# A change to a kernel

A Trainium2 kernel in raw Bass. Each change is traced through the code before it is run; then its result is given, and at the end why.

## The inputs

From the reference program:

~~~python
D_MODEL = 1024
BATCH = 1
SEQ = 256
DEPTH = 1
MEM_LEN = 256
EPS = 1e-6
M_HEADS = 4
M_DV = D_MODEL // 8
M_DQK = M_DV // 2
M_CONV = 4
M_CHUNK = 64
A_HEADS = 8
A_KV_HEADS = 2
A_DH = 64
WINDOW = 128
A_BLOCK = 128
X_HEADS = 4
X_DH = D_MODEL // X_HEADS
P_HEADS = 8
P_NKEYS = 128
P_EXPERTS = P_NKEYS * P_NKEYS
P_KEY_DIM = 128
P_TOPK = 16
P_TOKEN_BLOCK = 128
IN_SIZES = (M_HEADS * M_DQK, M_HEADS * M_DQK, M_HEADS * M_DV, M_HEADS * M_DV, M_HEADS, M_HEADS,
            A_HEADS * A_DH, A_KV_HEADS * A_DH, A_KV_HEADS * A_DH)
P_IN = sum(IN_SIZES)
MIX_WIDTH = M_HEADS * M_DV + A_HEADS * A_DH
PLE_DIM = 256
GLA_HEADS = 4
GLA_DK = D_MODEL // 8
GLA_DV = D_MODEL // 4
GLA_GATE_RANK = 16
GLA_GATE_TAU = 16.0
GLA_CHUNK = 64
MOBA_HEADS = 8
MOBA_DH = D_MODEL // 8
MOBA_BLOCK = 256
MOBA_TOPK = 3
MOBA_QCHUNK = 32
D_FF = 4 * D_MODEL
N_IN = sum(IN_SPLITS)
_drawn_inputs = setup_inputs
def setup_inputs(seed=0):
    out = dict(first_inputs(seed))
    for name, value in second_inputs(seed + 1).items():
        if name != "x":
            out[name + "_2"] = value
    return out
def setup_inputs(seed=0):
    import zlib
    import numpy as np
    out = dict(_drawn_inputs(seed))
    spreads = {}
    factors = {'g_mix': 3.775,
     'conv_b': 5.956,
     'b_igate': 200.0,
     'g_mhead': 7.543,
     'sinks': 6.415,
     'g_cross': 8.0,
     'g_mem': 8.0,
     'g_ffn': 8.0,
     'w_pq': 3.794,
     'sub_keys1': 3.843,
     'sub_keys2': 3.874,
     'expert_down': 4.24,
     'expert_up': 3.765,
     'g_final': 2.697,
     'norm_mix_2': 3.126,
     'gla_gate_b_2': 7.831,
     'gla_out_norm_2': 7.355,
     'moba_q_norm_2': 8.0,
     'moba_k_norm_2': 8.0,
     'norm_ple_2': 200.0,
     'norm_mlp_2': 8.0,
     'p_2': 6.369,
     'w_ple_gate_2': 8.0,
     'w_ple_2': 6.352}
    for name, (base, spread) in spreads.items():
        noise = np.random.default_rng([zlib.crc32(name.encode()), seed]).standard_normal(out[name].shape)
        drawn = base * np.exp(spread * noise) if base else spread * noise
        out[name] = __import__('jax').numpy.asarray(drawn.astype(out[name].dtype))
    for name, factor in factors.items():
        out[name] = (out[name] * factor).astype(out[name].dtype)
    return out
~~~

## The kernel

This version passes the check below. Parts that the changes do not touch are left out, as marked.

~~~python
from contextlib import ExitStack
import numpy as np
import concourse.bass as bass
from concourse import mybir
F32 = mybir.dt.float32
F32R = mybir.dt.float32r
I32 = mybir.dt.int32
U32 = mybir.dt.uint32
ALU = mybir.AluOpType
ACT = mybir.ActivationFunctionType
AX = mybir.AxisListType.X
EPS = 1e-6
# ... lines 13 to 16 left out
TILES = [("akv", 1, "f"), ("qk", 1, "f"), ("aq", 1, "f"), ("mv", 1, "t"), ("mo", 1, "t"), ("wo1", 2, "t"), ("xq", 2, "f"),
         ("xk", 2, "f"), ("xv", 2, "t"), ("xo", 2, "t"), ("pq", 4, "f"), ("gq", 1, "f"), ("gk", 1, "f"), ("gv", 2, "t"),
# ... lines 19 to 22 left out
for _name, _c, _ in TILES:
    FIRST[_name] = _n
    _n += 1 if _name == "akv" else 2 * _c
LAYERS = [("akv", 0), ("qk", 0), ("aq", 0), ("mv", 0), ("mo", 0), ("xk", 0), ("xk", 1), ("xv", 0), ("wo1", 0),
          ("wo1", 1), ("xv", 1), ("xq", 0), ("xq", 1), ("xo", 0), ("xo", 1), ("pq", 0), ("pq", 1), ("pq", 2),
# ... lines 28 to 39 left out
KIND = {name: kind for name, _, kind in TILES}
# ... lines 41 to 43 left out
    def __init__(self, sem, keys, by=1):
        dict.__init__(self)
        self.sem = sem
# ... lines 47 to 49 left out
def program(nc, A, out):
    ctx = ExitStack()
    with ctx:
        def sb(name, shape, dt=F32):
            return ctx.enter_context(nc.sbuf_tensor(name, shape, dt))
        def count(name, keys, by=1):
            return Count(ctx.enter_context(nc.semaphore(name)), keys, by)
# ... lines 57 to 59 left out
        X = sb("X", [128, 2, 1024])
# ... lines 61 to 73 left out
        ident = sb("ident", [128, 128])
# ... lines 75 to 102 left out
        def col(n):
            used_cols[0] += n
            assert used_cols[0] <= 352
            return st[:, used_cols[0] - n:used_cols[0]]
# ... lines 107 to 139 left out
        XG = pair(Bf[0])
# ... lines 141 to 143 left out
        GF = Bf[2][:, 1024:2048]
# ... lines 145 to 156 left out
        HG = XG
        dump = Bf[2][:, 0:1024]
        HS = [dump, GF]
# ... lines 160 to 190 left out
        LAST_XO, FIRST_PQ = NUM["xo", 1, 1], NUM["pq", 0, 0]
# ... lines 192 to 205 left out
        LEFT = {FIRST_PQ + 7: ("low", NUM["xo", 0, 0]), FIRST_PQ + 1: ("low", NUM["xo", 0, 1]),
                FIRST_PQ + 2: ("low", NUM["xo", 1, 0]), FIRST_PQ + 6: ("used", NUM["xo", 0, 0])}
# ... lines 208 to 218 left out
        norm = {key: (col(2), col(2), col(2)) for key in ("x", "mem", "h1", "x3", "x4")}
        norm.update({("h2", tb): (col(1), col(1), col(1)) for tb in range(2)})
        norm["hm"] = (col(8), col(8), col(8))
        for j in range(4):
            norm["bn", j] = (col(8), col(8), col(8))
            norm["o", j] = (col(2), col(2), col(2))
        den = col(8)
        swm_, sws, swk = ([col(4) for _ in range(4)] for _ in range(3))
# ... lines 227 to 233 stand in the diff
                                            "mem", "gb2", "bqk", "gffn", "gfin", "ggn", "gw2", "pT", "wple")}
        ld = {}
        for i in range(RING):
            ld.update(count(f"ring{i}", RINGED[i::RING], 16))
        ld[NUM["ple", 0, 0]] = at["wple"]
# ... lines 239 to 257 left out
        NORMS = ["x", "mem", "hm", "h1", ("h2", 0), ("h2", 1), ("final", 0), ("final", 1), ("bn", 0)]
        NORMS += [("o", j) for j in range(4)] + [("bn", j) for j in range(1, 4)] + ["x3", "x4"]
        sqs = count("sqs", [n for n in NORMS if n[0] != "bn"])
# ... lines 261 to 265 left out
        const = count("const", ["ident", "all"])
# ... lines 267 to 328 left out
        RES = [("wo1", k, tb) for k in range(2) for tb in range(2)] + [("xo", k, tb) for tb in range(2) for k in range(2)]
        RES += [(n, k, tb) for n in ("wo2", "dn") for k in range(2) for tb in range(2)]
        res = count("res", RES)
# ... lines 332 to 334 left out
        xpt = count("xpt", range(4))
        xgs = count("xgs", range(2))
        qsum = count("qsum", [0])
        scu = count("scu", range(8))
        idx = count("idx", ["best", (0, 0, 0)] + HT)
# ... lines 340 to 347 stand in the diff
        ats = count("ats", [0])
        sas = count("sas", [(n, hp) for n in range(3) for hp in range(2)])
        grg = count("grg", [(k, tb) for k in range(2) for tb in range(2)])
        ons = count("ons", [(tb, hp) for tb in range(2) for hp in range(2)])
        qns = count("qns", [(j, tb) for j in range(4) for tb in range(2)])
# ... lines 353 to 362 left out
        GROUPS = []
# ... lines 364 to 395 left out
        layer_groups("wo1", 0, lambda tb: res["wo1", 0, tb])
        pair_groups("sT", 3, lambda i: swt[i])
        GROUPS += [(("sV", 2), lo_part["att", 2])]
        layer_groups("wo1", 1, lambda tb: res["wo1", 1, tb])
# ... lines 400 to 403 left out
        GROUPS += [{"q": (("xq", p // 2, p % 2), xqs[p // 2, p % 2]), "S": (("XS", p), xex[p]),
                    "T": (("XT", p), xpt[p]), "V": (("XV", p), lo_part["o", p])}[s] for s, p in CROSS]
        GROUPS += [(("xo", 0, 0), res["xo", 0, 0]), (("xo", 1, 0), res["xo", 1, 0])]
        GROUPS += [(("h2T", 0, 0), lo_part["h2", 0, 0]), (("xo", 0, 1), res["xo", 0, 1])]
        GROUPS += [(("h2T", 0, 1), lo_part["h2", 0, 1]), (("xo", 1, 1), res["xo", 1, 1])]
# ... lines 409 to 415 stand in the diff
        GROUPS += [(("ple", tb, h), pws[tb, h]) for tb in range(2) for h in range(2)]
        GROUPS += [(("x2T", 0, k), lo_part["x2", 0, k]) for k in range(2)]
        GROUPS += [(("gv", 0, 0), gvs[0, 0])] + [(("x2T", 1, k), lo_part["x2", 1, k]) for k in range(2)]
        GROUPS += [(("gv", 1, 0), gvs[1, 0])]
        GROUPS += [(("gv", 0, 1), gvs[0, 1]), ("lr", glrs[0]), (("gv", 1, 1), gvs[1, 1])]
# ... lines 421 to 458 left out
        GROUPS += [(("yT", j), lo_part["y", j]) for j in range(2)] + [(("wo2", 0, 0), res["wo2", 0, 0])]
        GROUPS += [(("yT", j), lo_part["y", j]) for j in range(2, 4)] + [(("wo2", 0, 1), res["wo2", 0, 1])]
        layer_groups("wo2", 1, lambda tb: res["wo2", 1, tb])
# ... lines 462 to 464 left out
        for k in range(2):
            layer_groups("dn", k, lambda tb, k=k: res["dn", k, tb])
# ... lines 467 to 470 left out
        FIXED = {("xo", 0, 0): 4, ("xo", 1, 0): 5, ("xo", 0, 1): 6, ("xo", 1, 1): 7}
        for tb in range(2):
# ... lines 473 to 476 left out
        for tb in range(2):
# ... lines 478 to 488 left out
        for tb in range(2):
# ... lines 490 to 492 left out
        for key, freed in GROUPS:
            if key in FIXED:
                b = FIXED[key]
            elif key[0] == "acc":
# ... lines 497 to 572 left out
        for s, p in CROSS:
            if s == "q":
                f_marks("xq", p // 2, p % 2)
            else:
                MARKS += [("X" + s, p)]
        MARKS += [("xo", 0, 0), ("xo", 1, 0), ("h2T", 0, 0), ("low", 25), ("h2T", 0, 1), ("low", 26), ("low", 27),
                  ("pq", 0, 0), ("sc", 0, 0), ("used", 25), ("xo", 0, 1), ("used", 27), ("xo", 1, 1), ("h2T", 1, 0),
                  ("h2T", 1, 1), ("pq", 0, 1)]
        n = NUM["xo", 0, 0]
        assert n == 25
        USED.update({n: ("used", n), n + 1: ("xo", 0, 1), n + 2: ("used", n + 2), n + 3: ("xo", 1, 1),
                     FIRST_PQ: ("pq", 0, 1)})
        for h in range(8):
            for tb in range(2):
                for n in range(8):
                    i = 32 * h + 16 * tb + 2 * n
                    MARKS += [("ex", i), ("ex", i + 1)]
# ... lines 590 to 664 left out
        def ps_of(key):
            return banks[BANK[key][0]]
        block = ctx.enter_context(nc.Block())
        @block.sync
        def _(e):
            for tb in range(2):
                e.dma_start(X[:, tb, :], A["x"][tb * 128:tb * 128 + 128, :]).then_inc(at[f"x{tb}"][0], 16)
            for n in ASKED_FOR:
                name, k, h = HALVES[n]
                if (name, k, h) == ("xv", 0, 0):
                    e.dma_start(PWB[:, :], A["wple"]).then_inc(at["wple"][0], 16)
                    e.dma_start(pT[:, :, :], A["pT"]).then_inc(at["pT"][0], 16)
# ... lines 677 to 688 left out
            for k, tb, o, n in LAST:
                c = slice(k * 512 + o, k * 512 + o + n)
# ... lines 691 to 694 left out
        def _(e):
            e.memset(ident[:, :], 0.0).then_inc(gstep.sem)
# ... lines 697 to 730 left out
            for i in range(256):
# ... lines 732 to 738 left out
                if i == 2:
                    e.wait_ge(*pe["xo", 1, 1])
                if i == 6:
                    e.wait_ge(*pe["pq", 0, 1])
                if i >= NG:
                    e.wait_ge(*pe["ex", i - NG])
# ... lines 745 to 747 left out
            e.wait_ge(*pe["ex", 255])
# ... lines 749 to 752 left out
        def _(e):
# ... lines 754 to 818 left out
            def flip_block(key, name, k, tb):
                ps = bank((key, tb, k))
                e.wait_ge(*res[name, k, tb])
# ... lines 822 to 834 left out
            def flip(key, j, name):
                ps = bank((key, j))
                for tb in range(2):
                    e.wait_ge(*res[name, j // 2, tb])
                    for kk in range(2):
                        o = kk * 256 + tb * 128
                        m = e.transpose(ps[:, o:o + 128], X[:, tb, (2 * j + kk) * 128:(2 * j + kk + 1) * 128], ident[:, :])
                mark(m, (key, j))
            e.wait_ge(*gstep[1])
            for _ in range(22):
                e.matmul(banks[7][:, 0:128], ones[:, :], ones[:, :], start=True, stop=True)
            for j in range(4):
                turn("xT", j, X, [diags[:, 0, :], diags[:, 1, :]], [dg["x", 0], dg["x", 1]])
# ... lines 848 to 866 left out
            for tb in range(2):
                m = e.transpose(ps[:, tb * 128:tb * 128 + 128], avf[:, tb * 128:tb * 128 + 128], ident[:, :])
# ... lines 869 to 873 left out
            for z in range(2):
                m = e.matmul(ps[0:4, z * 256:z * 256 + 256], ident[0:8, 4 * z:4 * z + 4], gfe, start=True, stop=True)
# ... lines 876 to 881 left out
            for tb in range(2):
                for z, src in enumerate((aa, mm_)):
                    m = e.transpose(ps[:, 8 * tb + 4 * z:8 * tb + 4 * z + 4], src[:, tb * 128:tb * 128 + 128],
                                    ident[0:4, 0:4])
            mark(m, "acT")
            for j in range(4):
                ps = bank(("mT", j))
                for tb in range(2):
                    e.wait_ge(*dg["mem", tb])
                    for kk in range(2):
                        o = kk * 256 + tb * 128
                        m = e.transpose(ps[:, o:o + 128], mem[:, tb, (2 * j + kk) * 128:(2 * j + kk + 1) * 128], ident[:, :])
# ... lines 894 to 930 left out
            def head_turns(j):
                for i in (2 * j, 2 * j + 1):
                    ps = bank(("sT", i))
                    e.wait_ge(*swn[i])
                    for c in range(3):
                        m = e.transpose(ps[:, c * 128:c * 128 + 128], swP[i % 4][:, c * 128:c * 128 + 128], ident[:, :])
# ... lines 937 to 952 left out
            for j in range(2):
# ... lines 954 to 957 left out
                if j == 0:
                    e.wait_ge(*hmn[0])
                    for c in range(2):
                        ps = bank(("hmT", c))
                        for cc in range(2):
                            for tb in range(2):
                                m = e.transpose(ps[:, cc * 256 + tb * 128:cc * 256 + tb * 128 + 128],
                                                hm[:, tb, (2 * c + cc) * 128:(2 * c + cc + 1) * 128], ident[:, :])
# ... lines 966 to 980 left out
            for s, p in CROSS:
# ... lines 982 to 992 left out
                if s == "T":
                    ps = bank(("XT", p))
                    e.wait_ge(*xnm[p])
                    for mb in range(2):
                        for tb in range(2):
                            m = e.transpose(ps[:, mb * 256 + tb * 128:mb * 256 + tb * 128 + 128],
                                            xP[p % 3][:, tb * 256 + mb * 128:tb * 256 + mb * 128 + 128], ident[:, :])
# ... lines 1000 to 1012 left out
            for k in range(2):
                t_block("xo", k, 0, 0, oT, ot if k == 0 else None)
                mark(t_block("xo", k, 1, 0, oT, ot if k == 0 else None), ("xo", k, 0))
            def output_terms(k, h, terms):
                n = NUM["xo", k, h]
                e.wait_ge(*lo[n])
                w = [p[:, :].rearrange("p (k n) -> p k n", k=4) for p in PARTS[n]]
                ps = bank(("xo", k, 1)) if (h, terms[0]) == (0, 1) else ps_of(("xo", k, 1))
# ... lines 1021 to 1025 left out
            flip_block("h2T", "xo", 0, 0)
            mark(output_terms(0, 0, [1]), ("low", 25))
            flip_block("h2T", "xo", 1, 0)
# ... lines 1029 to 1050 left out
            e.wait_ge(*at["sk"])
            scores_block(0)
            mark(output_terms(0, 0, [2]), ("used", 25))
            mark(output_terms(0, 1, [0, 2]), ("xo", 0, 1))
            mark(output_terms(1, 0, [0, 2]), ("used", 27))
            mark(output_terms(1, 1, [1, 0, 2]), ("xo", 1, 1))
            def keep_warm(n):
                for _ in range(n):
                    e.matmul(banks[4][:, 0:128], ones[:, :], ones[:, :], start=True, stop=True)
            keep_warm(4)
            for k in range(2):
                flip_block("h2T", "xo", k, 1)
# ... lines 1063 to 1069 left out
            acc = [[bank(("acc", tb, h)) for h in range(2)] for tb in range(2)]
# ... lines 1071 to 1096 left out
            def turn_block(tb, k):
                ps = bank(("x2T", tb, k))
                e.wait_ge(*dg["x2", tb, k])
                for kk in range(4):
                    m = e.transpose(ps[:, kk * 128:kk * 128 + 128], HS[tb][:, (4 * k + kk) * 128:(4 * k + kk + 1) * 128],
                                    ident[:, :])
                mark(m, ("x2T", tb, k))
            for h in range(8):
                for tb in range(2):
                    for n in range(8):
                        for i in (32 * h + 16 * tb + 2 * n, 32 * h + 16 * tb + 2 * n + 1):
                            s = 16 * h + i % 16
                            e.wait_ge(*dgx[i])
                            e.wait_ge(*gath[i])
                            for hf in range(2):
                                m = e.matmul(acc[tb][hf][:, :], diags[:, i % 4, :],
                                             rows[i % NG][:, 1024 + 512 * hf:1536 + 512 * hf], start=(s == 0),
                                             stop=(s == 127))
# ... lines 1115 to 1120 stand in the diff
                            scores(SCORED[h, tb, n])
                        if (h, tb, n) in FEATURES:
                            features(*FEATURES[h, tb, n])
                        if (h, tb, n) == (7, 1, 4):
                            for k in range(2):
# ... lines 1126 to 1144 left out
            for hp in range(2):
                ps = bank(("z", hp))
                if hp == 0:
                    e.wait_ge(*glrs[0])
                    e.wait_ge(*at["gw2"])
# ... lines 1150 to 1169 left out
            for tb in range(2):
# ... lines 1171 to 1173 left out
                for h in range(4):
                    m = e.transpose(ps[:, h * 128:h * 128 + 128],
                                    klT[:, h * 256 + tb * 128:h * 256 + tb * 128 + 128], ident[:, :])
# ... lines 1177 to 1199 left out
            def turn_heads(j):
                for tb in range(2):
                    e.wait_ge(*qns[j, tb])
                for hp in range(2):
                    ps = bank(("bT", j, hp))
                    for c in range(2):
                        for tb in range(2):
                            h = 2 * hp + c
                            m = e.transpose(ps[:, c * 256 + tb * 128:c * 256 + tb * 128 + 128],
                                            QN[:, tb, h * 128:h * 128 + 128], ident[:, :])
# ... lines 1210 to 1242 left out
            for j in range(4):
                ps = bank(("oT2", j))
                for tb in range(2):
                    e.wait_ge(*ons[tb, j // 2])
                    for kk in range(2):
                        o = kk * 256 + tb * 128
                        m = e.transpose(ps[:, o:o + 128], oN[:, tb, (2 * j + kk) * 128:(2 * j + kk + 1) * 128],
                                        ident[:, :])
# ... lines 1251 to 1257 left out
            for h in range(11):
# ... lines 1259 to 1265 left out
                if 2 <= h < 10:
# ... lines 1267 to 1269 left out
                    for j in range(3):
                        m = e.transpose(ps[:, j * 128:j * 128 + 128], moP[p % 3][:, j * 128:j * 128 + 128], ident[:, :])
# ... lines 1272 to 1285 left out
            def turn_branches(j):
                ps = bank(("yT", j))
                for tb in range(2):
                    e.wait_ge(*wbs[j // 2, tb])
                    for kk in range(2):
                        o = kk * 256 + tb * 128
                        m = e.transpose(ps[:, o:o + 128], yg[:, tb, (2 * j + kk) * 128:(2 * j + kk + 1) * 128], ident[:, :])
# ... lines 1293 to 1314 left out
            for k in range(8):
                hf, r = k // 4, k % 4
                if r == 0:
                    pss = [bank(("dn", hf, tb)) for tb in range(2)]
                for h in range(2):
# ... lines 1320 to 1325 left out
                    for tb in range(2):
                        need = {2 * h + j: ulo[2 * r + h, j] for j in range(2)} if hf + tb == 0 else None
# ... lines 1328 to 1330 left out
                        if r == 3 and h == 1:
                            mark(m, ("dn", hf, tb))
# ... lines 1333 to 1340 left out
            for h in range(2):
# ... lines 1342 to 1344 left out
                for i, (_, tb, o, c) in enumerate(LAST[2:]):
# ... lines 1346 to 1354 left out
        def _(e):
# ... lines 1356 to 1385 left out
            def fetch(name, dst, src):
                e.dma_start(dst, src).then_inc(at[name][0], 16)
# ... lines 1388 to 1394 left out
            def sqrt(key):
                e.wait_ge(*var[key])
                v, ss = fin[key[1]][1:3] if key[0] == "final" else norm[key][1::-1]
                e.activation(ss, v, ACT.Sqrt).then_inc(root.sem)
            def square(key, src, *waits):
                for w in waits:
                    e.wait_ge(*w)
                e.activation(junk[:, 0, :], src[:, 0, :], ACT.Square, accum_out=norm[key][0][:, 0:1]).then_inc(sqs.sem)
# ... lines 1403 to 1407 left out
            square("x", X, at["x0"])
            sqrt("x")
            split_to(0)
            e.wait_ge(*at["gains"])
# ... lines 1412 to 1429 left out
            e.wait_ge(*at["thin"])
# ... lines 1431 to 1456 left out
            square("mem", mem, at["mem"])
# ... lines 1458 to 1492 left out
            def head_exps(j):
                e.wait_ge(*swm[j])
                for a in range(2):
                    P = swP[(2 * j + a) % 4]
                    for tb, (c0, c1) in enumerate(((0, 128), (128, 384))):
                        e.activation(P[:, c0:c1], P[:, c0:c1], ACT.Exp, bias=swm_[j][:, 2 * a + tb:2 * a + tb + 1],
                                     accum_out=sws[j][:, 2 * a + tb:2 * a + tb + 1])
# ... lines 1500 to 1509 left out
            for p in range(4):
                for tb in range(2):
                    e.wait_ge(*hnum[p, tb])
                    o = 1536 + 256 * (p % 2) + 128 * tb
                    m = e.activation(Bf[2 if p < 2 else 9][:, o:o + 128], hm[:, tb, p * 128:p * 128 + 128], ACT.Square,
                                     accum_out=norm["hm"][0][:, tb * 4 + p:tb * 4 + p + 1])
            m.then_inc(sqs.sem)
# ... lines 1517 to 1546 left out
            square("h1", X, res["wo1", 1, 0])
            sqrt("h1")
            def cross_exps(h):
                ps, P = ps_of(("XS", h)), xP[h % 3]
                e.wait_ge(*xmx[h])
                for tb in range(2):
                    m = e.activation(P[:, tb * 256:tb * 256 + 256], ps[:, tb * 256:tb * 256 + 256], ACT.Exp,
                                     scale=rs_[:, tb:tb + 1], bias=xmx_[h][:, tb:tb + 1], accum_out=xsm[h][:, tb:tb + 1])
# ... lines 1555 to 1565 left out
            fetch("gfin", GF, A["gfin"].partition_broadcast(128))
# ... lines 1567 to 1574 left out
            def square_block(tb):
                e.wait_ge(*res["xo", 1, tb])
                e.activation(XG[:, tb, :], X[:, tb, :], ACT.Square, accum_out=norm["h2", tb][0]).then_inc(sqs.sem)
# ... lines 1578 to 1605 left out
            def gates_exp(h, tb):
                gj = gw[:, tb, 16 * h:16 * h + 16]
                e.wait_ge(*gsub[h, tb])
                e.activation(gj, gj, ACT.Exp, accum_out=smx[:, 0:1]).then_inc(gexp.sem)
# ... lines 1610 to 1612 left out
            def row_diagonals(i, tb, s):
                e.wait_ge(*coef[i // 2])
                for z in range(2):
                    if i + z >= 4:
                        e.wait_ge(*pe["ex", i + z - 4])
                    e.activation(diags[:, (i + z) % 4, :], ident[:, :], ACT.Copy,
                                 scale=av_[:, tb, s + z:s + z + 1]).then_inc(dgx.sem)
            gates_exp(0, 0)
            e.activation(small[:, 61:62], epsc[:, :], ACT.Gelu)
            row_gelu(0, 0, 0)
            row_diagonals(0, 0, 0)
            e.wait_ge(*pe["pq", 0, 1])
            e.activation(qhT[:, :, 128:256], ps_of(("pq", 0, 1))[:, 0:256].rearrange("p (c t) -> p c t", c=2),
# ... lines 1626 to 1635 stand in the diff
                ps = ps_of(("x2T", tb, k))
                for kk in range(4):
                    m = e.activation(XT[0][:, 4 * k + kk, tb * 128:tb * 128 + 128], ps[:, kk * 128:kk * 128 + 128],
                                     ACT.Copy, scale=gains[:, 4, 4 * k + kk:4 * k + kk + 1])
                m.then_inc(hi_part.sem)
# ... lines 1641 to 1643 left out
            def first_block(n):
# ... lines 1645 to 1649 left out
                if n == 2:
                    sqrt(("final", 0))
# ... lines 1652 to 1654 left out
            for h in range(8):
                for tb in range(2):
                    for n in range(8):
# ... lines 1658 to 1663 left out
                        if (h, tb, n) == (7, 0, 3):
                            split_to(NUM["ple", 0, 0])
                            part(("p", 0), pR[0][:, :, :], pT[:, :, :], at["pT"])
# ... lines 1667 to 1686 left out
            sqrt(("final", 1))
# ... lines 1688 to 1701 left out
            e.wait_ge(*at["gb2"])
# ... lines 1703 to 1734 left out
            def squares(j):
                name, k = BN[j]
                for tb in range(2):
                    e.wait_ge(*pe[name, k, tb])
                    e.activation(SQ[:, tb, :], ps_of((name, k, tb))[:, :], ACT.Square).then_inc(bsq.sem)
# ... lines 1740 to 1759 left out
            e.wait_ge(*at["bqk"])
            turned_heads(0)
            split_to(n + 8)
            for j in range(4):
                tb, hp = j // 2, j % 2
                ps, ss = ps_of(("oN", tb, hp)), norm["o", j][0]
                e.wait_ge(*pe["oN", tb, hp])
                for c in range(2):
                    m = e.activation(klT[:, c * 256:c * 256 + 256], ps[:, c * 256:c * 256 + 256], ACT.Square,
                                     accum_out=ss[:, c:c + 1])
                m.then_inc(sqs.sem)
# ... lines 1771 to 1808 left out
            for h in range(11):
                gated(h)
                if h < 8:
                    P = moP[h % 3]
                    e.wait_ge(*mom_s[h])
                    for tb, (c0, c1) in enumerate(((0, 128), (128, 384))):
                        m = e.activation(P[:, c0:c1], P[:, c0:c1], ACT.Exp, bias=mom[h][:, tb:tb + 1],
                                         accum_out=mos[h][:, tb:tb + 1])
# ... lines 1817 to 1840 left out
            square("x3", X, res["wo2", 1, 0])
            sqrt("x3")
            for k in range(8):
                for h in range(2):
                    c = slice(4 * (k % 2) + 2 * h, 4 * (k % 2) + 2 * h + 2)
# ... lines 1846 to 1863 left out
            square("x4", X, res["dn", 1, 0])
# ... lines 1865 to 1873 left out
        def _(e):
# ... lines 1875 to 1880 left out
            def settle(ins):
                e.wait_ge(*step(ins))
# ... lines 1883 to 1903 left out
            def square(src, acc, dump):
                settle(e.tensor_tensor_reduce(dump, src, src, 1.0, 0.0, ALU.mult, ALU.add, acc))
            def variance(key, n):
                ss, v, q = norm[key]
                e.tensor_scalar(v, ss, 1.0 / n, EPS, ALU.mult, ALU.add).then_inc(var.sem)
# ... lines 1909 to 1911 left out
            def inverse(key):
                ss, v, q = norm[key]
# ... lines 1914 to 1918 left out
                e.tensor_tensor(ss, ss, q, ALU.mult).then_inc(inv.sem)
                e.wait_ge(*inv[key])
            def token_norm(key, src):
                square(src[:, 1, :], norm[key][0][:, 1:2], junk[:, 1, :])
                e.wait_ge(*sqs[key])
# ... lines 1924 to 1926 left out
            def residual(name, k, tb):
                e.wait_ge(*pe[name, k, tb])
                x = X[:, tb, k * 512:k * 512 + 512]
                e.tensor_tensor(x, ps_of((name, k, tb))[:, :], x, ALU.add).then_inc(res.sem)
            e.wait_ge(*at["x1"])
            token_norm("x", X)
            e.wait_ge(*const["ident"])
# ... lines 1934 to 1942 left out
            e.wait_ge(*at["convw"])
            e.wait_ge(*at["convb"])
# ... lines 1945 to 1960 left out
            e.wait_ge(*at["bif"])
            ps = ps_of("gateT")
            e.tensor_scalar(ip, ps[0:4, 0:256], bif[:, 0:1], None, ALU.add)
            e.tensor_scalar(z_, ps[0:4, 256:512], bif[:, 1:2], None, ALU.add).then_inc(gpre.sem)
# ... lines 1965 to 1971 left out
            e.tensor_tensor(mm_, bb, MM, ALU.add).then_inc(gates.sem)
            e.memset(V1[:, :, :, 128:129], 1.0).then_inc(vone.sem)
            split_to(9)
            e.wait_ge(*at["mem"])
# ... lines 1976 to 1980 left out
            e.wait_ge(*at["gmh"])
# ... lines 1982 to 1986 left out
            e.wait_ge(*at["sinks"])
# ... lines 1988 to 1990 left out
            for h in range(4):
# ... lines 1992 to 1994 left out
                e.tensor_tensor(d[:, 0:128], ps[:, 0:128], CT[:, :], ALU.add)
                e.tensor_tensor(d[:, 256:384], ps[:, 128:256], CT[:, :], ALU.add)
# ... lines 1997 to 1999 left out
                e.scalar_tensor_tensor(gbuf[h % 3], ps_of(("S", h))[:, 0:384], 0.125, d, ALU.mult,
                                       ALU.mult).then_inc(gms.sem)
                if h in (0, 1, 3):
                    split_to(12 + h - h // 3)
            def head_max(j):
# ... lines 2005 to 2008 left out
                for a in range(2):
                    P, ps = swP[(2 * j + a) % 4], ps_of(("sS", 2 * j + a))
                    e.tensor_tensor_reduce(P[:, 0:128], ps[:, 0:128], M1[:, 128:256], 0.125, NEG, ALU.add, ALU.max,
                                           mx[:, 2 * a:2 * a + 1])
                    m = e.tensor_tensor_reduce(P[:, 128:384], ps[:, 128:384], M1[:, :], 0.125, NEG, ALU.add, ALU.max,
# ... lines 2014 to 2018 left out
            def head_norm(j):
                sm = sws[j]
                e.wait_ge(*swe[j])
                settle(e.tensor_tensor(sm, sm, swk[j], ALU.add))
# ... lines 2023 to 2028 left out
            def att(j):
                part(("att", j), mixT, slice(4 + j, 5 + j), ps_of(("sV", j))[:, 0:256].unsqueeze(1))
# ... lines 2031 to 2042 left out
            e.wait_ge(*sqs["hm"])
# ... lines 2044 to 2055 left out
            for c in range(2):
                part(("hm", c), mixT, slice(2 * c, 2 * c + 2), half_ps(("hmT", c)))
# ... lines 2058 to 2079 left out
            e.wait_ge(*res["wo1", 1, 1])
            token_norm("h1", X)
# ... lines 2082 to 2112 left out
            part(("o", 0), oT, slice(0, 2), half_ps(("XV", 0)))
            cross_turned(3)
            for p in range(1, 4):
                part(("o", p), oT, slice(2 * p, 2 * p + 2), half_ps(("XV", p)))
            split_to(FIRST_PQ)
            def turned(tb, k):
                e.wait_ge(*hi_part["h2", tb, k])
                ps = ps_of(("h2T", tb, k))
                for kk in range(4):
                    j, c = 4 * k + kk, slice(tb * 128, tb * 128 + 128)
# ... lines 2123 to 2125 left out
            for k in range(2):
                residual("xo", k, 0)
            for k in range(2):
                turned(0, k)
            e.wait_ge(*sqs["h2", 0])
# ... lines 2131 to 2134 left out
            e.tensor_tensor(qhT[:, :, 0:128], y[:, :, 0, :], qhT[:, :, 0:128], ALU.add).then_inc(qsum.sem)
# ... lines 2136 to 2156 left out
            def candidates(h, tb):
# ... lines 2158 to 2164 left out
                s = step(e.tensor_tensor(cand.rearrange("p (a b) -> p a b", a=16),
                                         vt[:, 0, :].unsqueeze(2).to_broadcast([128, 16, 16]),
                                         vt[:, 1, :].unsqueeze(1).to_broadcast([128, 16, 16]), ALU.add))
                yield
                return s
            def experts(h, tb, a, b, bits=4):
# ... lines 2171 to 2188 left out
                s = step(e.tensor_reduce(si[:, :, a:b], eq[:, :, a:b, 0:w], AX, ALU.add))
                yield
                e.wait_ge(*s)
                s = step(e.scalar_tensor_tensor(ei[:, a:b], si[:, 0, a:b], 128.0, si[:, 1, a:b], ALU.mult, ALU.add))
# ... lines 2193 to 2214 left out
            def first_experts():
# ... lines 2216 to 2223 left out
                e.scalar_tensor_tensor(eidx[:, 0, 0:1], it[:, 0, 0:1], 128.0, it[:, 1, 0:1], ALU.mult,
                                       ALU.add).then_inc(idx.sem)
                settle(e.tensor_tensor(cand2[:, 0:64].rearrange("p (a b) -> p a b", a=8),
                                       vts[:, 0, 0:8].unsqueeze(2).to_broadcast([128, 8, 8]),
                                       vts[:, 1, 0:8].unsqueeze(1).to_broadcast([128, 8, 8]), ALU.add))
# ... lines 2229 to 2231 left out
                for _ in experts(0, 0, 1, 8, 3):
# ... lines 2233 to 2235 left out
            def first_sums():
# ... lines 2237 to 2249 left out
                settle(e.tensor_tensor(cand.rearrange("p (a b) -> p a b", a=16),
                                       vts[:, 0, :].unsqueeze(2).to_broadcast([128, 16, 16]),
                                       vts[:, 1, :].unsqueeze(1).to_broadcast([128, 16, 16]), ALU.add))
# ... lines 2253 to 2257 left out
            def scaled(tb):
                e.scalar_tensor_tensor(XG[:, tb, :], X[:, tb, :], norm["h2", tb][0], GB[:, :], ALU.mult,
                                       ALU.mult).then_inc(xgs.sem)
            first_experts()
            residual("xo", 0, 1)
            first_sums()
            residual("xo", 1, 1)
            e.wait_ge(*at["gffn"])
            scaled(0)
            turned(1, 0)
            turned(1, 1)
            first_rest()
            e.wait_ge(*sqs["h2", 1])
            variance(("h2", 1), 1024)
            e.wait_ge(*xgs[0])
# ... lines 2273 to 2290 stand in the diff
                e.tensor_scalar(v[:, 1:2], v[:, 1:2], 1.0 / 1024, EPS, ALU.mult, ALU.add).then_inc(var.sem)
            def final_root(tb):
                _, v, r, q, both = fin[tb]
                e.wait_ge(*root["final", tb])
                settle(e.reciprocal(r, r))
                settle(e.tensor_tensor(q, v, r, ALU.mult))
                settle(e.tensor_tensor(q, q, r, ALU.mult))
                settle(e.tensor_scalar(q, q, -0.5, 1.5, ALU.mult, ALU.add))
                e.tensor_tensor(r, r, q, ALU.mult).then_inc(inv.sem)
                e.wait_ge(*inv["final", tb])
                settle(e.tensor_tensor(both, r[:, 0:1], r[:, 1:2], ALU.mult))
                for k in range(2):
                    c = slice(512 * k, 512 * k + 512)
                    e.tensor_scalar(HS[tb][:, c], HG[:, tb, c], both, None, ALU.mult).then_inc(dg.sem)
            def final_scale(tb):
                e.tensor_scalar(X[:, tb, :], HG[:, tb, :], fin[tb][2][:, 0:1], None, ALU.mult)
            def final_turned(tb, k):
                e.wait_ge(*hi_part["x2", tb, k])
                ps = ps_of(("x2T", tb, k))
                for kk in range(4):
                    j, c = 4 * k + kk, slice(tb * 128, tb * 128 + 128)
                    m = e.scalar_tensor_tensor(XT[1][:, j, c], ps[:, kk * 128:kk * 128 + 128], gains[:, 4, j:j + 1],
                                               XT[0][:, j, c].bitcast(F32), ALU.mult, ALU.subtract)
# ... lines 2314 to 2321 stand in the diff
                if n == 3:
                    final_root(0)
                if n == 4:
                    final_scale(0)
                if n >= 5 and n < 7:
                    final_turned(0, n - 5)
            ahead = rest()
            for h in range(8):
                for tb in range(2):
                    if h + tb > 0:
                        e.wait_ge(*ready[h, tb])
                    for n in range(8):
                        i, s = 32 * h + 16 * tb + 2 * n, 16 * h + 2 * n
                        for z in range(2):
                            R = rows[(i + z) % NG]
                            e.wait_ge(*gath[i + z])
                            m = e.tensor_tensor_reduce(R[:, 0:1024], R[:, 0:1024], XG[:, tb, :], 1.0, 0.0, ALU.mult,
                                                       ALU.add, av_[:, tb, s + z:s + z + 1])
                        m.then_inc(dot.sem)
                        if i == 0:
                            for _ in weights(0, 0):
# ... lines 2343 to 2347 left out
                        if i == 0:
                            for _ in experts(0, 0, 8, 16):
# ... lines 2350 to 2358 left out
                        for _ in range(ops):
# ... lines 2360 to 2362 left out
                        if (h, tb, n) == (7, 0, 4):
                            split_to(NUM["ple", 0, 0])
                            part(("p", 0), pR, slice(0, 2), pT[:, :, :])
                        if (h, tb) == (7, 1):
                            first_block(n)
            n = NUM["gv", 0, 0]
            assert parted[0] == n
            parted[0] += 1
            w = PARTS[n]
# ... lines 2372 to 2378 stand in the diff
            final_root(1)
            split_to(n + 2)
            for k in range(2):
                final_turned(1, k)
            final_scale(1)
            split_to(n + 5)
# ... lines 2385 to 2387 left out
            e.tensor_tensor_scan(lfb, scanm, zb, 0.0, ALU.mult, ALU.add).then_inc(lfs.sem)
            for h in range(2):
                c = slice(h * 512, h * 512 + 512)
# ... lines 2391 to 2409 left out
            def head_norm(j):
                name, k = BN[j]
                ss = norm["bn", j][0]
                for tb in range(2):
                    e.wait_ge(*bsq[j, tb])
                    m = e.tensor_reduce(ss[:, 4 * tb:4 * tb + 4], SQ[:, tb, :].rearrange("p (h d) -> p h d", h=4), AX,
                                        ALU.add)
# ... lines 2417 to 2420 left out
                for tb in range(2):
                    e.tensor_tensor(QN[:, tb, :].rearrange("p (h d) -> p h d", h=4),
                                    ps_of((name, k, tb))[:, :].rearrange("p (h d) -> p h d", h=4),
                                    ss[:, 4 * tb:4 * tb + 4].unsqueeze(2).to_broadcast([128, 4, 128]),
                                    ALU.mult).then_inc(qns.sem)
            e.wait_ge(*at["ggn"])
# ... lines 2427 to 2434 left out
            for n in range(3):
                for hp in range(2):
# ... lines 2437 to 2440 left out
                    else:
                        e.wait_ge(*ets["dec"])
                        e.wait_ge(*sas[n - 1, hp])
                        for c in range(2):
                            h = 2 * hp + c
                            m = e.scalar_tensor_tensor(SA[n][:, h * 256:h * 256 + 256],
                                                       SA[n - 1][:, h * 256:h * 256 + 256],
                                                       dec[:, h * 4 + n:h * 4 + n + 1], ps[:, c * 256:c * 256 + 256],
                                                       ALU.mult, ALU.add)
# ... lines 2450 to 2456 left out
            for j in range(4):
                tb, hp = j // 2, j % 2
                ps = ps_of(("oN", tb, hp))
                e.wait_ge(*sqs["o", j])
# ... lines 2461 to 2474 left out
            for j in range(4):
                part(("oN", j), oT2, slice(2 * j, 2 * j + 2), half_ps(("oT2", j)))
            def gated(i):
                name, k, h = GATED[i]
                if name == "wa" and h:
                    c = slice(k * 512, k * 512 + 512)
# ... lines 2481 to 2486 left out
            for h in range(11):
                if h < 8:
# ... lines 2489 to 2493 left out
                    e.tensor_tensor_reduce(P[:, 0:128], ps[:, 0:128], b[:, 128:256], SC, NEG, ALU.add, ALU.max,
                                           mx[:, 0:1])
                    e.tensor_tensor_reduce(P[:, 128:384], ps[:, 128:384], b, SC, NEG, ALU.add, ALU.max,
# ... lines 2497 to 2507 left out
                if h >= 3 and h % 2 == 0:
                    p = h - 3
                    part(("m", p // 2), mT_, slice(p - 1, p + 1), half_ps(("mV", p // 2)))
            gated(11)
            for k in range(2):
                c = slice(k * 512, k * 512 + 512)
                split_to(NUM["wb", k, 0] + 3)
                if k == 1:
                    for j in range(2):
                        part(("y", j), yR, slice(2 * j, 2 * j + 2), half_ps(("yT", j)))
                for tb in range(2):
# ... lines 2519 to 2522 left out
                    e.tensor_tensor(yg[:, tb, c], yg[:, tb, c], tmp[:, tb, c], ALU.add).then_inc(wbs.sem)
                split_to(NUM["wb", k, 1] + 3)
            for j in range(2, 4):
                part(("y", j), yR, slice(2 * j, 2 * j + 2), half_ps(("yT", j)))
# ... lines 2527 to 2538 left out
            e.wait_ge(*res["wo2", 1, 1])
            token_norm("x3", X)
            settle(e.tensor_tensor(rsq, norm["x3"][0], norm["x3"][0], ALU.mult))
            for k in range(8):
                for h in range(2):
                    c = slice(4 * (k % 2) + 2 * h, 4 * (k % 2) + 2 * h + 2)
                    u = U[k // 2]
                    e.wait_ge(*rlu[k, h])
                    for i in range(2):
                        m = e.tensor_tensor(rel[h][:, i, :], ps_of(("up", k, h, i))[:, 0:256], rel[h][:, i, :], ALU.add)
# ... lines 2549 to 2554 left out
            def down(k, tb):
                e.wait_ge(*pe["dn", k, tb])
                x = X[:, tb, k * 512:k * 512 + 512]
                e.scalar_tensor_tensor(x, ps_of(("dn", k, tb))[:, :], rsq[:, tb:tb + 1], x, ALU.mult,
                                       ALU.add).then_inc(res.sem)
# ... lines 2560 to 2573 left out
            e.wait_ge(*res["dn", 1, 1])
            token_norm("x4", X)
            e.wait_ge(*pws[1, 1])
            for k, tb, o, n in LAST:
                c = slice(k * 512 + o, k * 512 + o + n)
# ... lines 2579 to 2581 left out
                e.tensor_tensor(y, y, X[:, tb, c], ALU.add).then_inc(pgo.sem)
            assert parted[0] == len(HALVES)
def layout(inp):
# ... lines 2585 to 2605 left out
    src = {"qk": w[:, 0:512], "aq": aq, "mv": w[:, 512:1024], "mo": w[:, 1024:1536], "wo1": wo,
           "xq": g["w_xq"][0], "xk": g["w_xk"][0], "xv": g["w_xv"][0], "xo": g["w_xo"][0], "pq": g["w_pq"][0]}
    v = g["w_in_2"][0]
    at = 0
    for name, n in (("gq", 512), ("gk", 512), ("gv", 1024), ("lr", 16), ("gr", 1024), ("bq", 1024), ("bk", 1024),
                    ("bv", 1024), ("ga", 1024), ("gb", 1024)):
        src[name] = v[:, at:at + n]
        at += n
# ... lines 2614 to 2616 left out
    wt = np.stack([t for name, _, kind in TILES for t in halves(src[name], kind)])
    thin = np.concatenate([w[:, 1536:1544], src["lr"]], axis=1)
    return {
# ... lines 2620 to 2625 left out
        "sinks": g["sinks"][0][order], "gmh": g["g_mhead"][0], "gffn": g["g_ffn"][0], "gfin": g["g_final"],
# ... lines 2627 to 2631 left out
        "ex": np.concatenate([g["expert_down"][0], g["expert_up"][0]], axis=1),
# ... lines 2633 to 2645 left out
~~~

## The check

Each version is built for the chip and then run in the instruction-level simulator with its race detector on. The run must end, and the outputs must be finite and agree with the reference within bounds. A version can fail by a data race, a semaphore race, a deadlock, NaN or inf, wrong values, a read of memory that it has not written, or a refusal by the build. The simulator fills memory that was never written with NaN and refuses most reads of bytes that still belong to an earlier tile.

## Change 1, to the kernel above

~~~diff
--- before.py
+++ after.py
@@ -227,7 +227,7 @@
         nsink = col(16)
         rs_, rn_ = col(2), col(2)
         xmx_, xsm = ([col(2) for _ in range(4)] for _ in range(2))
-        fin = [(col(2), col(2), col(2), col(2), col(1)) for _ in range(2)]
+        fin = [(col(3), col(2), col(2), col(2), col(1)) for _ in range(2)]
         mom, mos = ([col(2) for _ in range(8)] for _ in range(2))
         rsq = col(2)
         at = {n: landed(f"c_{n}") for n in ("x0", "x1", "gains", "convw", "convb", "bif", "sinks", "gmh", "sk", "thin",
@@ -340,8 +340,7 @@
         gsub = count("gsub", HT)
         dot = count("dot", range(128))
         coef = count("coef", range(128))
-        h3 = count("h3", [(tb, h) for tb in range(2) for h in range(2)])
-        hgs = count("hgs", range(2))
+        hgs = count("hgs", [(tb, h) for tb in range(2) for h in range(2)])
         lfs = count("lfs", [0, 1])
         gqs = count("gqs", range(2))
         kds = count("kds", ["kd", "kl"])
@@ -409,7 +408,7 @@
         GROUPS += [(("pq", 0, 0), qsum[0]), (("sc", 0, 0), sc_read[0])]
         GROUPS += [(("h2T", 1, k), lo_part["h2", 1, k]) for k in range(2)]
         GROUPS += [(("pq", 0, 1), qhs[0])]
-        GROUPS += [(("acc", tb, h), h3[tb, h]) for tb in range(2) for h in range(2)]
+        GROUPS += [(("acc", tb, h), sqs["final", tb]) for tb in range(2) for h in range(2)]
         GROUPS += [(("sc", 0, 1), scs[0, 1])]
         for h in range(1, 8):
             GROUPS += [(("pq", h), qhs[h]), (("sc", h), scs[h])]
@@ -1115,6 +1114,11 @@
                             mark(m, ("ex", i))
                         if (h, tb, n) == (0, 0, 0):
                             scores_block(1)
+                        if (h, n) == (3, 4):
+                            e.wait_ge(*res["xo", 1, tb])
+                            for hf in range(2):
+                                e.matmul(acc[tb][hf][:, :], ident[:, :], X[:, tb, hf * 512:hf * 512 + 512], start=False,
+                                         stop=False)
                         if (h, tb, n) in PIECES:
                             piece(*PIECES[h, tb, n])
                         if (h, tb, n) in SCORED:
@@ -1626,10 +1630,12 @@
                          ACT.Copy).then_inc(qhs.sem)
             scores_block(1)
             def final_sum(tb):
-                e.wait_ge(*h3[tb, 1])
-                e.activation(dump, X[:, tb, :], ACT.Square, accum_out=fin[tb][0][:, 0:1])
+                e.wait_ge(*pe["ex", 239 + 16 * tb])
+                for h in range(2):
+                    e.activation(dump[:, h * 512:h * 512 + 512], ps_of(("acc", tb, h))[:, :], ACT.Square,
+                                 accum_out=fin[tb][0][:, 2 * h:2 * h + 1])
             def final_gained(tb):
-                e.wait_ge(*hgs[tb])
+                e.wait_ge(*hgs[tb, 1])
                 e.activation(GB[:, :], HG[:, tb, :], ACT.Square, accum_out=fin[tb][0][:, 1:2]).then_inc(sqs.sem)
             def final_turned(tb, k):
                 e.wait_ge(*pe["x2T", tb, k])
@@ -2273,18 +2279,16 @@
             def rest():
                 for g in range(1, 16):
                     yield from topk(g // 2, g % 2)
-            def residual_sum(tb):
+            def gain_sum(tb):
+                e.wait_ge(*at["gfin"])
                 e.wait_ge(*pe["ex", 239 + 16 * tb])
                 for h in range(2):
-                    x = X[:, tb, h * 512:h * 512 + 512]
-                    e.tensor_tensor(x, ps_of(("acc", tb, h))[:, :], x, ALU.add).then_inc(h3.sem)
-            def gain_sum(tb):
-                e.wait_ge(*at["gfin"])
-                e.wait_ge(*h3[tb, 1])
-                e.tensor_tensor(HG[:, tb, :], X[:, tb, :], GF, ALU.mult).then_inc(hgs.sem)
+                    c = slice(h * 512, h * 512 + 512)
+                    e.tensor_tensor(HG[:, tb, c], ps_of(("acc", tb, h))[:, :], GF[:, c], ALU.mult).then_inc(hgs.sem)
             def final_var(tb):
                 ss, v, r, _, _ = fin[tb]
                 e.wait_ge(*sqs["final", tb])
+                settle(e.tensor_tensor(ss[:, 0:1], ss[:, 0:1], ss[:, 2:3], ALU.add))
                 settle(e.tensor_scalar(v[:, 0:1], ss[:, 0:1], 1.0 / 1024, EPS, ALU.mult, ALU.add))
                 settle(e.reciprocal(r[:, 0:1], v[:, 0:1]))
                 settle(e.tensor_tensor(v[:, 1:2], ss[:, 1:2], r[:, 0:1], ALU.mult))
@@ -2314,8 +2318,6 @@
                 m.then_inc(lo_part.sem)
             def first_block(n):
                 if n == 0:
-                    residual_sum(0)
-                if n == 1:
                     gain_sum(0)
                 if n == 2:
                     final_var(0)
@@ -2372,7 +2374,6 @@
             for c, ready_hi, m in ((slice(0, 1024), gv_hi[0], gv_lo), (slice(1024, 2048), hi[n], lo)):
                 e.wait_ge(*ready_hi)
                 e.tensor_tensor(w[1][:, c], loaded(n)[:, c], w[0][:, c].bitcast(F32), ALU.subtract).then_inc(m.sem)
-            residual_sum(1)
             gain_sum(1)
             split_to(n + 1)
             final_var(1)
~~~

### Trace

1. Hunks in order.
 - `fin`: first member grows from `col(2)` to `col(3)`, two more columns of `st`.
 - Counts: `h3` removed; `hgs` gets four keys `(tb, h)`.
 - `GROUPS`: the four `acc` banks are now freed by `sqs["final", tb]`.
 - TensorE: at `(h, n) == (3, 4)`, for each `tb`, two matmuls of `ident` by `X` into `acc[tb][hf]`, neither start nor stop.
 - ScalarE `final_sum`: waits `pe["ex", 239 + 16 * tb]` and squares both acc banks into `dump`, sums in columns 0 and 2. `final_gained` waits `hgs[tb, 1]`.
 - VectorE: `residual_sum` removed; `gain_sum` multiplies the acc banks by `GF` into `HG`; `final_var` adds column 2 to column 0.
 - `first_block` runs `gain_sum(0)` at n=0; `residual_sum(1)` is dropped after the loop.

2. Does `st` still hold the columns? Printed calls: five norms 30, h2 6, hm 24, bn 96, o 24, `den` 8, sw lists 48, `nsink` 16, `rs_`/`rn_` 4, xmx/xsm 16, fin 20, mom/mos 32, `rsq` 2. The sum is 326, against `assert used_cols[0] <= 352`. Further `col` calls may stand in left-out lines, so the total cannot be formed. Nothing printed breaks the limit.

3. Does the identity matmul fall inside an open group? `s = 16 * h + i % 16`. For each tb the start is at s=0 (h=0) and the stop at s=127 (h=7, n=7). At h=3, n=4, both matmuls for s=56 and s=57 have been issued and s=58 follows. With `start=False` the bits set at s=0 make the bank add. Each bank gets X exactly once, because the condition is met once per tb. The output is 512 fp32 columns, one bank. Both operands are float32 in SBUF at partition 0, as in the transposes of X with `ident`.

4. Is X the right value then? `RES` lists xo as (0,0), (1,0), (0,1), (1,1) in (k, tb), so `e.wait_ge(*res["xo", 1, tb])` covers both halves of that tb. The next printed writer of X is `final_scale(0)` at n=4 of (7,1). It follows `pe["ex", 239]`, and matmuls complete in program order, so the TensorE read is over. For tb=1, `pe["ex", 255]` does the same. The wait cannot deadlock: `flip_block` on the same queue already needed those values. `ident` was covered by `dg["x", tb]`, which VectorE raises after its wait on `const["ident"]`.

5. Is the value unchanged? Before, X became acc + X and HG became X times GF. Now acc already holds acc + X, and HG takes it times GF. `final_scale` rebuilds X from HG, so the missing update of X is not read on printed lines. The sum of squares is split over columns 0 and 2. `final_gained` writes column 1, which the third column leaves alone. `final_var` joins 0 and 2 under `settle` before dividing by 1024. Arithmetic holds.

6. Counts. VectorE increments `hgs` twice per `gain_sum`: values 1, 2, then 3, 4. `hgs[0, 1]` is 2 and `hgs[1, 1]` is 4, so ScalarE reads HG only when both halves are written. `sqs` still gets one increment per `("final", tb)`, on the GB activation. The two new squares precede it on the strict FIFO queue of ScalarE. Columns 0 and 2 are therefore covered as column 0 was.

7. Is a bank reused too early? `sqs["final", tb]` follows both ScalarE squares and, through `hgs[tb, 1]`, both VectorE products. It frees the bank later than `h3` did, but safely. A cycle would need those two engines to wait for a later TensorE group first. `gain_sum(0)` needs only `at["gfin"]` and ex 239, and x2T of tb 0 already needs the norm that follows the same increment. For tb=1 the ScalarE order between the loop and `sqrt(("final", 1))` is left out, as is the bank picker; no cycle appears on printed lines.

8. `dump` is `HS[0]`. `final_root(0)` writes it and `turn_block(0, k)` reads it. `final_sum(1)` overwrites it. The removed wait was `h3[1, 1]`, itself behind ex 255. If the tb-0 turns stand in the (7,1,4) branch whose body is left out, they precede matmul 255 on TensorE, and the new direct wait orders them too. HG aliases XG: row 0 was last read by dots at (7,0,7), before ex 239 could complete. Row 1 was last read before ex 255 could complete. `GF` is overwritten by `final_root(1)` only after `gain_sum(1)` and the `sqs` round trip.

9. Who touches the acc banks after ex 239? ScalarE: `e.wait_ge(*pe["ex", 239 + 16 * tb])` then an activation reading `ps_of(("acc", tb, h))`. VectorE: the same wait, then `e.tensor_tensor(HG[:, tb, c], ps_of(("acc", tb, h))[:, :], GF[:, c], ...)`. Both start from one TensorE increment, walk h=0 then h=1, and read all 128 partitions. Is either read ordered after the other?

10. The old code had the edge: `final_sum` waited `h3[tb, 1]`, incremented by VectorE after its last PSUM read, and then read X in SBUF. That wait went with `h3`. The remaining edge, `hgs[tb, 1]`, stands in `final_gained`, the function that squares HG rather than the banks. No VectorE wait on the squares comes before `gain_sum`; `final_var` waits `sqs["final", tb]` after it. The exact call slot of `final_sum(0)` on ScalarE is left out, but a slot is not a semaphore. The pair is unordered for tb=0 and again for tb=1.

11. Do two reads matter? The Trainium skill's PSUM page states that two different engines on one bank and quadrant at once raise `PSUM_COLLISION`, ScalarE read with VectorE read included, and that colliding readers mostly get wrong data. The other printed places where both engines read one bank are ordered: `bsq[j, tb]` before `head_norm`, `hi_part` before `final_turned`, `sqs["o", j]` before the oN product. Whether the simulator's detector counts a read against a read, the skill does not say; this is the main doubt.

12. Weighing. Group state, values, counts, column layout and reuse of `dump`, HG and X close on printed lines. The open fault is the unordered pair of PSUM reads, first met for acc (0, 0) after ex 239. The forecast is a PSUM bank conflict between ScalarE and VectorE, with a pass as the alternative if only pairs containing a write are counted.

Verdict before the run: it fails with a data race (chance of passing: 42 in 100).

### Result

The version failed with a data race.

~~~text
PsumBankConflict: PSUM bank conflict (core 0): Activation READ(ps4) and the earlier DVE READ(ps4) both use PSUM bank 4, partitions 0-31, and nothing orders them: the earlier instruction is DVE instruction #1368 and engine Activation is only synchronized with DVE instructions through #1367.
Prior Instruction I-11316 : DVE TensorTensor wait:S[pe]>=361 out=[dt.float32@B0_set:[[2048, 128], [1, 512]]] in=[dt.float32@ps4_set:[[512, 128], [1, 512]], dt.float32@B2_set+1024:[[2048, 128], [1, 512]]] op=AluOpType.mult  update:S[hgs]++1
Current Instruction I-8593 : ACT Activation wait:S[pe]>=361 out=[dt.float32@B2_set:[[2048, 128], [1, 512]], dt.float32@st_set+272:[[352, 128], [1, 1]]] in=[dt.float32@ps4_set:[[512, 128], [1, 512]], 0, 1, 0] func=ActivationFunctionType.Square 
~~~

## Trying a fix

Steps 9 and 10 found it: in `final_sum`, the first Square reads ps4 after `pe>=361` alone, unordered with DVE #1368, the product in `gain_sum` that increments `hgs`. Each Square needs `hgs[tb, h]`, covering both banks and both `tb`; the reverse order would need a new count.

~~~diff
--- before.py
+++ after.py
@@ -1633,4 +1633,5 @@
                 e.wait_ge(*pe["ex", 239 + 16 * tb])
                 for h in range(2):
+                    e.wait_ge(*hgs[tb, h])
                     e.activation(dump[:, h * 512:h * 512 + 512], ps_of(("acc", tb, h))[:, :], ACT.Square,
                                  accum_out=fin[tb][0][:, 2 * h:2 * h + 1])
~~~

Each Square now follows the VectorE read of its own bank, and `sqs["final", tb]` still follows both. No count changes. `gain_sum` stands where `residual_sum` stood and waits on nothing from the squares, so the new wait closes no printed cycle. What remains is a fault that the conflict hid, such as a wrong value or an order in left-out lines around `final_sum`; a pass is likely. Chance of passing: 88 in 100.

The patched version passed the check.

The run confirms that waiting `hgs[tb, h]` before each Square orders the two readers of every acc bank; the chip was not tried. The patch cures the fault. Since `gain_sum` itself waits `pe["ex", 239 + 16 * tb]`, the kept TensorE wait in `final_sum` adds no order. The patch also fixes the order, VectorE first on each bank; the change stands whole. The printed code shows no further place to mend.

## Why change 1 failed

The rule comes from the Trainium skill's PSUM page: two engines may not use one bank and quadrant at the same time, two reads included, so a semaphore has to order them. Before the change, ScalarE waited for `h3[tb, 1]` and squared X in SBUF, so VectorE alone read the acc banks.

A chip could be harmed too, if the two reads overlap in time: the page gives `PSUM_COLLISION` and mostly wrong data for that (not run here).

The trace in hindsight. The forecast of a data race was right, by the right cause; steps 9 and 10 decided it and hold. The recounts hold: 326 printed columns with 272 before `fin`, s=56 and 57 before the identity matmul with 58 next, and `hgs` values 2 and 4. The result settles the doubt of step 11: the checker counts a read against a read. The pass of the patched version agrees with steps 3 to 6 on the identity matmul, column 2 and the `hgs` counts. Step 7 rested partly on the left-out bank picker and ScalarE order, and step 8 partly on the left-out (7,1,4) body.

To carry over. When a change makes two engines access the same bank and quadrant of PSUM, be it by reads or writes, look for a semaphore that orders the two accesses; a shared wait on the TensorE producer does not order them.
